# A change to a kernel

A Trainium2 kernel in Tile. Each change is traced through the code before it is run; then its result is given, and at the end why.

## The inputs

From the reference program:

~~~python
D_MODEL = 1024
BATCH = 1
SEQ = 256
DEPTH = 2
D_CONV = D_MODEL
CONV_GROUPS = 8
SHORT_CONV_K = 3
D_RNN = D_MODEL
RNN_HEADS = 4
RNN_HEAD_DIM = D_RNN // RNN_HEADS
RNN_CONV_K = 4
LRU_C = 8.0
N_BRANCH = 2
D_FF = 2816
D_IN = 3 * D_CONV + 2 * D_RNN + N_BRANCH * D_MODEL
SPLITS = (D_CONV, 2 * D_CONV, 3 * D_CONV, 3 * D_CONV + D_RNN, 3 * D_CONV + 2 * D_RNN)
ALPHA = (2.0 * DEPTH) ** 0.25
BETA = (8.0 * DEPTH) ** -0.25
LN_EPS = 1e-5
kernel_name = "hybrid_shortconv_rglru_macaron_deepnorm"
_drawn_inputs = setup_inputs
def setup_inputs(seed: int = 0) -> dict:
    key = jax.random.key(seed)
    ks = jax.random.split(key, 20)
    f32 = jnp.float32
    nrm = lambda k, shape, scale: jax.random.normal(k, shape, f32) * scale
    x = jax.random.normal(ks[0], (BATCH, SEQ, D_MODEL), f32)
    w_in = nrm(ks[1], (DEPTH, D_MODEL, D_IN), D_MODEL ** -0.5)
    b_merge = nrm(ks[2], (DEPTH, N_BRANCH * D_MODEL), 0.1)
    sc_w = nrm(ks[3], (DEPTH, SHORT_CONV_K, D_CONV), SHORT_CONV_K ** -0.5)
    rc_w = nrm(ks[4], (DEPTH, RNN_CONV_K, D_RNN), RNN_CONV_K ** -0.5)
    rc_b = nrm(ks[5], (DEPTH, D_RNN), 0.02)
    rg_w = nrm(ks[6], (DEPTH, 2, RNN_HEADS, RNN_HEAD_DIM, RNN_HEAD_DIM), RNN_HEAD_DIM ** -0.5)
    rg_b = nrm(ks[7], (DEPTH, 2, D_RNN), 0.1)
    u = jax.random.uniform(ks[8], (DEPTH, D_RNN), f32, 0.9, 0.999)
    s_a = u ** (1.0 / LRU_C)
    a_param = jnp.log(s_a) - jnp.log1p(-s_a)
    w_out_conv = nrm(ks[9], (DEPTH, D_CONV, D_MODEL), D_CONV ** -0.5)
    w_out_rnn = nrm(ks[10], (DEPTH, D_RNN, D_MODEL), D_RNN ** -0.5)
    w_o = nrm(ks[11], (DEPTH, D_MODEL, D_MODEL), BETA * D_MODEL ** -0.5)
    ffn_w1 = nrm(ks[12], (DEPTH, 2, D_MODEL, 2 * D_FF), D_MODEL ** -0.5)
    ffn_w2 = nrm(ks[13], (DEPTH, 2, D_FF, D_MODEL), BETA * D_FF ** -0.5)
    ln_g = 1.0 + nrm(ks[14], (DEPTH, 3, D_MODEL), 0.02)
    ln_b = nrm(ks[15], (DEPTH, 3, D_MODEL), 0.02)
    return {"x": x, "w_in": w_in, "b_merge": b_merge, "sc_w": sc_w, "rc_w": rc_w,
            "rc_b": rc_b, "rg_w": rg_w, "rg_b": rg_b, "a_param": a_param,
            "w_out_conv": w_out_conv, "w_out_rnn": w_out_rnn, "w_o": w_o,
            "ffn_w1": ffn_w1, "ffn_w2": ffn_w2, "ln_g": ln_g, "ln_b": ln_b}
def setup_inputs(seed=0):
    import zlib
    import numpy as np
    out = dict(_drawn_inputs(seed))
    spreads = {}
    factors = {'b_merge': 5.035, 'rc_b': 3.927, 'rg_b': 8.0}
    for name, (base, spread) in spreads.items():
        noise = np.random.default_rng([zlib.crc32(name.encode()), seed]).standard_normal(out[name].shape)
        drawn = base * np.exp(spread * noise) if base else spread * noise
        out[name] = __import__('jax').numpy.asarray(drawn.astype(out[name].dtype))
    for name, factor in factors.items():
        out[name] = (out[name] * factor).astype(out[name].dtype)
    return out
~~~

## The kernel

This version passes the check below.

~~~python
import math
from contextlib import ExitStack
import concourse.bass as bass
import concourse.tile as tile
from concourse import mybir
from concourse.masks import make_identity
from concourse._compat import with_exitstack
F32 = mybir.dt.float32
F32R = mybir.dt.float32r
AF = mybir.ActivationFunctionType
ALU = mybir.AluOpType
P = 128
NBUF = 6
NRAW = 4
NSLOT = 22
LAG = 3
LOOK = 6
NFILL = 2
MIX = [
    (t.rstrip("0123"), int(t[-1]) if t[-1].isdigit() else 0)
    for t in (
        "x0 c0 x1 v0 x2 b0 rg0 x3 c1 rg1 v1 rg2 b1 rg3 sqrt c2 v2 b2 c3 v3 b3 lru0 gb0 lru1 "
        "wc0 wc1 wc2 lru2 wc3 ga0 ga1 lru3 ga2 ga3 y0 y1 y2 y3 gb1 gb2 gb3 wr0 wr1 wr2 wr3"
    ).split()
]
class Unit:
    def __init__(self, srcs, shape):
        self.srcs, self.shape = srcs, shape
@with_exitstack
def trunk_kernel(
    ctx: ExitStack,
    tc: tile.TileContext,
    x: bass.AP,
    w_in: bass.AP,
    b_merge: bass.AP,
    sc_w: bass.AP,
    rc_w: bass.AP,
    rc_b: bass.AP,
    rg_w: bass.AP,
    rg_b: bass.AP,
    a_param: bass.AP,
    w_out_conv: bass.AP,
    w_out_rnn: bass.AP,
    w_o: bass.AP,
    ffn_w1: bass.AP,
    ffn_w2: bass.AP,
    ln_g: bass.AP,
    ln_b: bass.AP,
    out: bass.AP,
):
    nc = tc.nc
    _, S, D = x.shape
    DEPTH = w_in.shape[0]
    DFF = ffn_w2.shape[2]
    NT = S // P
    KD = D // P
    KF = DFF // P
    NPF = KF // 2
    ALPHA = (2.0 * DEPTH) ** 0.25
    EPS = 1e-5
    GC = math.sqrt(2.0 / math.pi)
    NPAIR = KD // 2
    const = ctx.enter_context(tc.tile_pool(name="const", bufs=1))
    praw = ctx.enter_context(tc.tile_pool(name="praw", bufs=NRAW))
    phi = ctx.enter_context(tc.tile_pool(name="phi", bufs=NBUF))
    plo = ctx.enter_context(tc.tile_pool(name="plo", bufs=NBUF))
    act = ctx.enter_context(tc.tile_pool(name="act", bufs=NSLOT))
    small = ctx.enter_context(tc.tile_pool(name="small", bufs=4))
    pw = ctx.enter_context(tc.tile_pool(name="pw", bufs=8, space=bass.MemoryType.PSUM))
    def slot(name, dt=F32):
        return act.tile([P, 2, S], dt, tag="s", name=name)
    def bank(name):
        return pw.tile([P, 512], F32, tag="w", name=name)
    def f(ap):
        return ap.bitcast(F32)
    ident = const.tile([P, P], F32, name="ident")
    xtok = const.tile([P, NT, D], F32, name="xtok")
    xh = const.tile([P, KD, S], F32R, name="xh")
    xl = const.tile([P, KD, S], F32R, name="xl")
    gB = const.tile([P, D], F32, name="gB")
    bB = const.tile([P, D], F32, name="bB")
    NV = 13 * KD
    O_BM, O_SC, O_RC, O_RB, O_RG, O_A = 0, 2 * KD, 5 * KD, 9 * KD, 10 * KD, 12 * KD
    vec = const.tile([P, DEPTH, NV], F32, name="vec")
    hbm = const.tile([P, DEPTH, 2 * KD], F32, name="hbm")
    hrg = const.tile([P, DEPTH, 2 * KD], F32, name="hrg")
    sp2 = const.tile([P, DEPTH, KD], F32, name="sp2")
    tiny = const.tile([P, 1], F32, name="tiny")
    mhalf = const.tile([P, 1], F32, name="mhalf")
    def load_x(hh):
        for t in range(NT):
            cols = slice(hh * 512, (hh + 1) * 512)
            nc.sync.dma_start(out=xtok[:, t, cols], in_=x[0, t * P : (t + 1) * P, cols])
    rows = []
    def load_vectors():
        for l in range(DEPTH):
            r = const.tile([NV, P], F32, name=f"rows{l}")
            for src, o, n in (
                (b_merge[l], O_BM, 2 * KD),
                (sc_w[l].rearrange("k d -> (k d)"), O_SC, 3 * KD),
                (rc_w[l].rearrange("k d -> (k d)"), O_RC, 4 * KD),
                (rc_b[l], O_RB, KD),
                (rg_b[l].rearrange("k d -> (k d)"), O_RG, 2 * KD),
                (a_param[l], O_A, KD),
            ):
                nc.sync.dma_start(out=r[o : o + n, :], in_=src.rearrange("(r p) -> r p", p=P))
            rows.append(r)
    def vectors_pe():
        ps = bank("vps")
        for l in range(DEPTH):
            nc.tensor.transpose(ps[:, l * NV : (l + 1) * NV], rows[l], ident[:NV, :NV])
        nc.scalar.copy(vec.rearrange("p l v -> p (l v)"), ps[:, : DEPTH * NV])
    def vectors_post():
        nc.vector.tensor_scalar_mul(hbm, vec[:, :, O_BM : O_BM + 2 * KD], 0.5)
        nc.vector.tensor_scalar_mul(hrg, vec[:, :, O_RG : O_RG + 2 * KD], 0.5)
        a = vec[:, :, O_A : O_A + KD]
        shp = [P, DEPTH, KD]
        t = {n: const.tile(shp, F32, name=f"sp_{n}") for n in ("na", "e", "base", "d", "q", "acc")}
        nc.vector.scalar_tensor_tensor(t["na"], a, -1.0, a, op0=ALU.mult, op1=ALU.min)
        nc.gpsimd.memset(t["base"], math.e)
        nc.gpsimd.tensor_tensor(t["e"], t["base"], t["na"], op=ALU.pow)
        nc.vector.tensor_scalar_add(t["d"], t["e"], 2.0)
        nc.vector.reciprocal(t["d"], t["d"])
        nc.vector.tensor_mul(t["d"], t["d"], t["e"])
        nc.vector.tensor_mul(t["q"], t["d"], t["d"])
        nc.vector.tensor_scalar_mul(t["acc"], t["q"], 1.0 / 19)
        for n in (17, 15, 13, 11, 9, 7, 5, 3):
            nc.vector.scalar_tensor_tensor(
                t["acc"], t["acc"], 1.0 / n, t["q"], op0=ALU.add, op1=ALU.mult
            )
        nc.vector.scalar_tensor_tensor(t["acc"], t["acc"], 1.0, t["d"], op0=ALU.add, op1=ALU.mult)
        nc.vector.tensor_scalar(t["na"], a, -1.0, 0.0, op0=ALU.mult, op1=ALU.max)
        nc.vector.scalar_tensor_tensor(
            t["na"], t["acc"], 2.0, t["na"], op0=ALU.mult, op1=ALU.add
        )
        nc.vector.tensor_scalar_mul(sp2, t["na"], 2.0)
    units = []
    def unit(srcs, shape):
        units.append(Unit(srcs, shape))
        return units[-1]
    def unit_a(w, c0):
        return unit([(0, w[:, c0 : c0 + 256].rearrange("(k p) c -> p k c", p=P))], (KD, 256))
    def unit_b(w, q):
        return unit([(0, w[q * 256 : (q + 1) * 256, :].rearrange("(k p) c -> p k c", p=P))], (2, D))
    def unit_half(parts, h):
        n = 512 // len(parts)
        srcs = []
        for i, (w, c0) in enumerate(parts):
            s = w[h * 512 : (h + 1) * 512, c0 : c0 + n].rearrange("(k p) c -> p k c", p=P)
            srcs.append((i * n, s))
        return unit(srcs, (4, 512))
    def emit_unit(u, parts=1, first=False):
        raw = praw.tile([P, 2048], F32, tag="raw", name="raw")
        hi = phi.tile([P, 2048], F32R, tag="hi", name="hi")
        lo = plo.tile([P, 2048], F32R, tag="lo", name="lo")
        view = lambda t: t.rearrange("p (a b) -> p a b", b=u.shape[-1])
        n, m = u.shape[0] // parts, 2048 // parts
        for i in range(parts):
            for c0, src in u.srcs:
                nc.sync.dma_start(
                    out=view(raw)[:, i * n : (i + 1) * n, c0 : c0 + src.shape[-1]], in_=src[:, i * n : (i + 1) * n, :]
                )
            part = slice(i * m, (i + 1) * m)
            (nc.vector.tensor_copy if first else nc.scalar.copy)(hi[:, part], raw[:, part])
            nc.vector.tensor_sub(lo[:, part], raw[:, part], f(hi[:, part]))
        u.h, u.l = view(hi), view(lo)
    def mm(ps, lhs, rhs, first, last):
        nc.tensor.matmul(ps, lhs, rhs, start=first, stop=last)
    def mm_cols(ps, u, c, xs, first=True, last=True):
        for k, ah, al in xs:
            mm(ps, u.h[:, k, c : c + P], ah, first and k == xs[0][0], False)
        for k, ah, al in xs:
            mm(ps, u.h[:, k, c : c + P], al, False, False)
        for k, ah, al in xs:
            mm(ps, u.l[:, k, c : c + P], ah, False, last and k == xs[-1][0])
    def split(name, v):
        h, lo = slot(name + "h", F32R), slot(name + "l", F32R)
        nc.scalar.copy(h, v)
        nc.vector.tensor_sub(lo, v, f(h))
        return h, lo
    steps = []
    def step(pe=None, post=None, free=0, need=()):
        steps.append((pe, post, free, need))
    def x_pairs():
        return [(k, xh[:, k, :], xl[:, k, :]) for k in range(KD)]
    def transpose_x(t, hh):
        ps = bank("xT")
        for i in range(4):
            c = 4 * hh + i
            nc.tensor.transpose(ps[:, i * P : (i + 1) * P], xtok[:, t, c * P : (c + 1) * P], ident)
        v = ps.rearrange("p (k s) -> p k s", s=P)
        dh = xh[:, 4 * hh : 4 * hh + 4, t * P : (t + 1) * P]
        dl = xl[:, 4 * hh : 4 * hh + 4, t * P : (t + 1) * P]
        nc.scalar.copy(dh, v)
        nc.vector.tensor_sub(dl, v, f(dh))
    def load_gb(l, n):
        nc.sync.dma_start(out=gB, in_=ln_g[l, n : n + 1, :].broadcast_to([P, D]))
        nc.sync.dma_start(out=bB, in_=ln_b[l, n : n + 1, :].broadcast_to([P, D]))
    def layer_norm(t, acc, c, last):
        st = small.tile([P, len(acc), 6], F32, tag="st", name="st")
        mv = small.tile([P, 2], F32, tag="mv", name="mv")
        rs = small.tile([P, 1], F32, tag="rs", name="rs")
        z = xtok[:, t, :]
        for i, (c0, n, ps) in enumerate(acc):
            zc = z[:, c0 : c0 + n]
            nc.vector.scalar_tensor_tensor(zc, ps, c, zc, op0=ALU.mult, op1=ALU.add)
            nc.vector.bn_stats(st[:, i, :], zc)
        nc.vector.bn_aggr(mv, st)
        nc.vector.tensor_scalar_add(rs, mv[:, 1:2], EPS)
        nc.gpsimd.tensor_tensor(rs, rs, mhalf, op=ALU.pow)
        for hh in range(2):
            s_ = slice(hh * 512, (hh + 1) * 512)
            nc.vector.scalar_tensor_tensor(z[:, s_], z[:, s_], mv[:, 0:1], gB[:, s_], op0=ALU.subtract, op1=ALU.mult)
            nc.vector.scalar_tensor_tensor(z[:, s_], z[:, s_], rs, bB[:, s_], op0=ALU.mult, op1=ALU.add)
            if last:
                nc.sync.dma_start(out=out[0, t * P : (t + 1) * P, s_], in_=z[:, s_])
            elif t == 0:
                transpose_x(t, hh)
    def form_b(us, stat, c, l, n, last):
        Q = len(us)
        cuts = [[(0, 512), (512, 512)] for _ in range(NT)]
        if last:
            cuts[NT - 1] = [(0, 256), (256, 256), (512, 256), (768, 256)]
        acc = {}
        def pe(q, t, i):
            c0, n_ = cuts[t][i]
            if q == 0:
                acc[t, i] = bank("acc")[:, :n_]
            for kk in range(2):
                sh, sl = stat(q, kk, t)
                wh, wl = us[q].h[:, kk, c0 : c0 + n_], us[q].l[:, kk, c0 : c0 + n_]
                mm(acc[t, i], sh, wh, q == 0 and kk == 0, False)
                mm(acc[t, i], sl, wh, False, False)
                mm(acc[t, i], sh, wl, False, q == Q - 1 and kk == 1)
        for q in range(Q - LAG):
            step(lambda q=q: [pe(q, t, i) for t in range(NT) for i in range(len(cuts[t]))],
                 (lambda: load_gb(l, n)) if q == 0 else None, 1, [us[q]])
        for t in range(NT):
            for i in range(len(cuts[t])):
                for q in range(Q - LAG, Q):
                    free = int(t == NT - 1 and i == len(cuts[t]) - 1)
                    step(lambda q=q, t=t, i=i: pe(q, t, i), None, free, [us[q]])
            step(None, lambda t=t: layer_norm(t, [(*cuts[t][i], acc[t, i]) for i in range(len(cuts[t]))], c, last))
    def filler(us, post, tokens_first):
        ps = {}
        nb = len(us) // 2
        def pe(t, b, h):
            if h == 0:
                ps[t, b] = bank("fill")
            u, p_, o = us[2 * b + h], ps[t, b], t * P
            ks = [4 * h + kk for kk in range(4)]
            for kk, k in enumerate(ks):
                mm(p_, xh[:, k, o : o + P], u.h[:, kk, :], k == 0, False)
            for kk, k in enumerate(ks):
                mm(p_, xl[:, k, o : o + P], u.h[:, kk, :], False, False)
            for kk, k in enumerate(ks):
                mm(p_, xh[:, k, o : o + P], u.l[:, kk, :], False, k == KD - 1)
        order = [(t, b, h) for t in range(NT) for b in range(nb) for h in range(2)]
        if not tokens_first:
            order = [(t, b, h) for b in range(nb) for h in range(2) for t in range(NT)]
        for i, (t, b, h) in enumerate(order):
            if tokens_first and i == len(order) // 2:
                step(lambda: (transpose_x(1, 0), transpose_x(1, 1)))
            if not tokens_first and (t, b, h) in ((0, 0, 0), (0, 0, 1)):
                step(lambda h=h: [transpose_x(t, h) for t in range(NT)])
            step(lambda t=t, b=b, h=h: pe(t, b, h), (lambda t=t, b=b: post(t, b, ps[t, b])) if h == 1 else None,
                 int(t == 1), [us[2 * b + h]])
        step(None, lambda: nc.scalar.mul(xtok, xtok, ALPHA))
    def ffn(l, i, n, last):
        w1, w2 = ffn_w1[l, i], ffn_w2[l, i]
        hs = {}
        fill = [unit_half([(w1, 256 * b), (w1, DFF + 256 * b)], h) for b in range(NFILL) for h in range(2)]
        ga, up = {}, {}
        for j in range(NFILL, NPF):
            ga[j] = unit_a(w1, 256 * j)
            up[j] = unit_a(w1, DFF + 256 * j)
        us = [unit_b(w2, q) for q in range(NPF)]
        def swish(g, u, shape, name):
            v = slot(name)
            o = v.rearrange("p a b -> p (a b)")[:, : shape]
            nc.scalar.activation(o, g, AF.Tanh, scale=0.5)
            nc.vector.scalar_tensor_tensor(o, o, 1.0, g, op0=ALU.add, op1=ALU.mult)
            nc.vector.tensor_mul(o, o, u)
            return v
        tok = {}
        def post_fill(t, b, ps):
            tok[t, b] = swish(ps[:, 0:256], ps[:, 256:512], 256, "hf")
        filler(fill, post_fill, (l, i) != (0, 0))
        def fill_transposes(b):
            ps = bank("hT")
            h, lo = slot("h0h", F32R), slot("h0l", F32R)
            for t in range(NT):
                v = tok[t, b].rearrange("p a b -> p (a b)")
                for c in range(2):
                    nc.tensor.transpose(ps[:, c * S + t * P : c * S + (t + 1) * P], v[:, c * P : (c + 1) * P], ident)
            p3 = ps.rearrange("p (c s) -> p c s", s=S)
            nc.scalar.copy(h, p3)
            nc.vector.tensor_sub(lo, p3, f(h))
            hs[b] = h, lo
        banks = {}
        def pe(j, which, u):
            b = bank("gu")
            banks[j, which] = b
            for c in range(2):
                mm_cols(b[:, c * S : (c + 1) * S], u, c * P, x_pairs())
        def post(j):
            v = swish(banks[j, 0], banks[j, 1], 512, "hv")
            hs[j] = split("h", v)
        for j in range(NFILL, NPF):
            step(lambda j=j: pe(j, 0, ga[j]), None, 1, [ga[j]])
            if j == NFILL:
                for b in range(NFILL):
                    step(lambda b=b: fill_transposes(b))
            step(lambda j=j: pe(j, 1, up[j]), lambda j=j: post(j), 1, [up[j]])
        form_b(us, lambda q, kk, t: [v[:, kk, t * P : (t + 1) * P] for v in hs[q]], 0.25, l, n, last)
    def mixer(l, n):
        w = w_in[l]
        fill = [unit_half([(w, 3 * D + 512 * b)], h) for b in range(2) for h in range(2)]
        cols = {"c": (w, D), "v": (w, 2 * D), "b": (w, 0), "y": (w, 4 * D), "ga": (w, 5 * D), "gb": (w, 6 * D),
                "wc": (w_out_conv[l], 0), "wr": (w_out_rnn[l], 0)}
        U = {}
        for key, j in MIX:
            if key in cols:
                U[key, j] = unit_a(cols[key][0], cols[key][1] + 256 * j)
            elif (key, j) == ("rg", 0):
                for g in range(2):
                    U["rg", g] = unit(
                        [(0, rg_w[l, g].rearrange("h (i p) j -> p (h i) j", p=P))], (2 * NPAIR, 256)
                    )
        us = [unit_b(w_o[l], q) for q in range(NPAIR)]
        V = lambda o, c: vec[:, l, o + c : o + c + 1]
        T = {}
        B = {}
        def post_fill(t, b, ps):
            T["xt", t, b] = slot("xt").rearrange("p a b -> p (a b)")
            nc.scalar.copy(T["xt", t, b], ps)
        filler(fill, post_fill, True)
        def x_transposes(j):
            B["x", j] = bank("x")
            for c in range(2):
                for t in range(NT):
                    o = (j % 2) * 256 + c * P
                    nc.tensor.transpose(
                        B["x", j][:, c * S + t * P : c * S + (t + 1) * P], T["xt", t, j // 2][:, o : o + P], ident
                    )
        def proj(key, j):
            b = bank(key)
            B[key, j] = b
            for c in range(2):
                mm_cols(b[:, c * S : (c + 1) * S], U[key, j], c * P, x_pairs())
        def ch(b, c):
            return b[:, c * S : (c + 1) * S]
        def post_x(j):
            ps, xc = B["x", j], slot("xc")
            for c in range(2):
                g = 2 * j + c
                nc.scalar.activation(
                    xc[:, c, :], ch(ps, c), AF.Identity, scale=V(O_RC + 3 * KD, g), bias=V(O_RB, g)
                )
                for d in (1, 2, 3):
                    nc.vector.scalar_tensor_tensor(
                        xc[:, c, d:], ch(ps, c)[:, : S - d], V(O_RC + (3 - d) * KD, g), xc[:, c, d:],
                        op0=ALU.mult, op1=ALU.add,
                    )
            T["xc", j] = xc
            T["xs", j] = split("xc", xc)
        def post_c(j):
            T["cs", j] = slot("cs")
            nc.scalar.copy(T["cs", j].rearrange("p a b -> p (a b)"), B["c", j])
        def post_v(j):
            cv, o = T["cs", j], slot("cvc")
            flat = cv.rearrange("p a b -> p (a b)")
            nc.vector.tensor_mul(flat, flat, B["v", j])
            for c in range(2):
                g = 2 * j + c
                nc.scalar.activation(o[:, c, :], cv[:, c, :], AF.Copy, scale=V(O_SC + 2 * KD, g))
                for d in (1, 2):
                    nc.vector.scalar_tensor_tensor(
                        o[:, c, d:], cv[:, c, : S - d], V(O_SC + (2 - d) * KD, g), o[:, c, d:],
                        op0=ALU.mult, op1=ALU.add,
                    )
            T["cvc", j] = o
        def post_b(j):
            o = T["cvc", j].rearrange("p a b -> p (a b)")
            nc.vector.tensor_mul(o, o, B["b", j])
            T["yc", j] = split("yc", T["cvc", j])
        def rg(g, hd):
            b = bank("rg")
            B["rg", g] = b
            h, lo = T["xs", hd]
            for c in range(2):
                mm_cols(ch(b, c), U["rg", g], c * P, [(2 * hd + i, h[:, i, :], lo[:, i, :]) for i in range(2)])
        def post_rg(hd):
            ti, s = slot("ti"), slot("s")
            for c in range(2):
                ck = 2 * hd + c
                nc.scalar.activation(
                    ti[:, c, :], ch(B["rg", 0], c), AF.Tanh, scale=0.5, bias=hrg[:, l, ck : ck + 1]
                )
            for c in range(2):
                ck = 2 * hd + c
                nc.scalar.activation(
                    s[:, c, :], ch(B["rg", 1], c), AF.Tanh, scale=0.5, bias=hrg[:, l, KD + ck : KD + ck + 1]
                )
            for c in range(2):
                ck = 2 * hd + c
                sp = sp2[:, l, ck : ck + 1]
                nc.scalar.activation(s[:, c, :], s[:, c, :], AF.Tanh, scale=sp, bias=sp)
            xc = T["xc", hd]
            nc.vector.scalar_tensor_tensor(xc, ti, 1.0, xc, op0=ALU.add, op1=ALU.mult)
            T["s", hd] = s
        def sqrt_all():
            for hd in range(NPAIR):
                T["y", hd] = slot("y")
                nc.scalar.activation(T["y", hd], T["s", hd], AF.Sqrt, bias=tiny)
        def lru(hd):
            s, y, e = T["s", hd], T["y", hd], T["xc", hd]
            d, q, a = slot("d"), slot("q"), slot("a")
            nc.scalar.activation(q, y, AF.Square)
            nc.vector.scalar_tensor_tensor(d, s, 1.0, y, op0=ALU.add, op1=ALU.mult)
            nc.vector.reciprocal(d, d)
            nc.vector.tensor_add(q, q, s)
            nc.vector.tensor_mul(q, q, d)
            nc.scalar.activation(a, q, AF.Square)
            nc.vector.scalar_tensor_tensor(a, s, 1.0, a, op0=ALU.add, op1=ALU.mult)
            nc.scalar.activation(a, a, AF.Copy, scale=-0.5, bias=1.0)
            nc.vector.tensor_mul(q, q, e)
            nc.vector.tensor_copy(q[:, :, 0:1], e[:, :, 0:1])
            for c in range(2):
                nc.vector.tensor_tensor_scan(d[:, c, :], a[:, c, :], q[:, c, :], 0.0, op0=ALU.mult, op1=ALU.add)
            T["h", hd] = d
        def post_y(j):
            ps, v = B["y", j], slot("gv")
            o = v.rearrange("p a b -> p (a b)")
            nc.scalar.activation(o, ps, AF.Square)
            nc.scalar.activation(o, o, AF.Copy, scale=0.044715, bias=1.0)
            nc.vector.tensor_mul(o, o, ps)
            nc.scalar.activation(o, o, AF.Tanh, scale=GC)
            nc.vector.scalar_tensor_tensor(o, o, 1.0, ps, op0=ALU.add, op1=ALU.mult)
            nc.vector.tensor_mul(v, v, T["h", j])
            T["yr", j] = split("yr", v)
        def gate(key, j, o):
            t = slot(key)
            for c in range(2):
                ck = o + 2 * j + c
                nc.scalar.activation(
                    t[:, c, :], ch(B[key, j], c), AF.Tanh, scale=0.5, bias=hbm[:, l, ck : ck + 1]
                )
            T[key, j] = t
        def out_proj(key, src, j):
            b = bank(key)
            B[key, j] = b
            xs = [(k, T[src, k // 2][0][:, k % 2, :], T[src, k // 2][1][:, k % 2, :]) for k in range(KD)]
            for c in range(2):
                for part in (xs[: KD - 2], xs[KD - 2 :]):
                    mm_cols(ch(b, c), U[key, j], c * P, part, part[0][0] == 0, part[0][0] > 0)
        def post_wc(j):
            T["ya", j] = slot("ya")
            nc.scalar.copy(T["ya", j].rearrange("p a b -> p (a b)"), B["wc", j])
        def post_ga(j):
            gate("ga", j, 0)
            y = T["ya", j]
            nc.vector.scalar_tensor_tensor(y, T["ga", j], 1.0, y, op0=ALU.add, op1=ALU.mult)
        def post_gb(j):
            gate("gb", j, KD)
        def post_wr(j):
            m = T["gb", j]
            t = m.rearrange("p a b -> p (a b)")
            nc.vector.scalar_tensor_tensor(t, t, 1.0, B["wr", j], op0=ALU.add, op1=ALU.mult)
            nc.vector.scalar_tensor_tensor(m, m, 0.25, T["ya", j], op0=ALU.mult, op1=ALU.add)
            T["m", j] = split("m", m)
        post = {"x": post_x, "c": post_c, "v": post_v, "b": post_b, "rg": post_rg, "y": post_y, "wc": post_wc,
                "ga": post_ga, "gb": post_gb, "wr": post_wr}
        for key, j in MIX:
            after = lambda key=key, j=j: post[key](j)
            if key == "sqrt":
                step(None, sqrt_all)
            elif key == "lru":
                step(None, lambda j=j: lru(j))
            elif key == "x":
                step(lambda j=j: x_transposes(j), after)
            elif key == "rg":
                step(lambda j=j: (rg(0, j), rg(1, j)), after, 2 * int(j == NPAIR - 1), [U["rg", 0], U["rg", 1]])
            elif key in ("wc", "wr"):
                src = {"wc": "yc", "wr": "yr"}[key]
                step(lambda key=key, j=j, src=src: out_proj(key, src, j), after, 1, [U[key, j]])
            else:
                step(lambda key=key, j=j: proj(key, j), after, 1, [U[key, j]])
        form_b(us, lambda q, kk, t: [v[:, kk, t * P : (t + 1) * P] for v in T["m", q]], 0.5, l, n, False)
    for l in range(DEPTH):
        ffn(l, 0, 0, False)
        mixer(l, 1)
        ffn(l, 1, 2, l == DEPTH - 1)
    nc.scalar.preload_act_table(AF.Tanh)
    make_identity(nc, ident)
    nc.vector.memset(tiny, 1e-30)
    nc.vector.memset(mhalf, -0.5)
    for hh in range(2):
        load_x(hh)
        emit_unit(units[hh], 2, hh == 0)
    done, freed = 2, 0
    for i, (pe, post, free, need) in enumerate(steps):
        while done < min(len(units), freed + LOOK):
            emit_unit(units[done])
            done += 1
        if pe:
            pe()
        if post:
            post()
        freed += free
        if i == 8:
            load_vectors()
        if i == 16:
            vectors_pe()
            vectors_post()
_INS = ["x", "w_in", "b_merge", "sc_w", "rc_w", "rc_b", "rg_w", "rg_b", "a_param",
        "w_out_conv", "w_out_rnn", "w_o", "ffn_w1", "ffn_w2", "ln_g", "ln_b"]
_OUTS = [((1, 256, 1024), "float32")]
def kernel(**inputs):
    import numpy as _np
    import concourse.bacc as _bacc
    import concourse.tile as _tile
    from concourse import mybir as _mybir
    from concourse.bass_utils import run_bass_kernel_spmd as _run
    nc = _bacc.Bacc("TRN2", target_bir_lowering=False, num_devices=1)
    arrays, args = {}, []
    for name in _INS:
        a = _np.ascontiguousarray(inputs[name])
        arrays[f"in_{name}_dram"] = a
        args.append(nc.dram_tensor(f"in_{name}_dram", a.shape, _mybir.dt.from_np(a.dtype), kind="ExternalInput").ap())
    for i, (shape, dtype) in enumerate(_OUTS):
        dt = _mybir.dt.from_np(_np.dtype(dtype))
        args.append(nc.dram_tensor(f"out_{i}_dram", shape, dt, kind="ExternalOutput").ap())
    with _tile.TileContext(nc) as tc:
        trunk_kernel(tc, *args)
    r = _run(nc, [arrays], core_ids=[0])
    got = tuple(r.results[0][f"out_{i}_dram"] for i in range(len(_OUTS)))
    return got[0]
~~~

## The check

Each version is built for the chip and then run in the instruction-level simulator with its race detector on. The run must end, and the outputs must be finite and agree with the reference within bounds. A version can fail by a data race, a semaphore race, a deadlock, NaN or inf, wrong values, a read of memory that it has not written, or a refusal by the build. The simulator fills memory that was never written with NaN and refuses most reads of bytes that still belong to an earlier tile. Tile gives a tile its slot at its first write; tiles of one tag take their slots in the order in which the code first writes them, while other ready work may be reordered; a deadlock over slots is found when the kernel is built.

## Change 1, to the kernel above

~~~diff
--- before.py
+++ after.py
@@ -12,7 +12,7 @@
 P = 128
 NBUF = 6
 NRAW = 4
-NSLOT = 22
+NSLOT = 14
 LAG = 3
 LOOK = 6
 NFILL = 2
@@ -77,6 +77,8 @@
     xtok = const.tile([P, NT, D], F32, name="xtok")
     xh = const.tile([P, KD, S], F32R, name="xh")
     xl = const.tile([P, KD, S], F32R, name="xl")
+    yh = const.tile([P, KD, S], F32R, name="yh")
+    yl = const.tile([P, KD, S], F32R, name="yl")
     gB = const.tile([P, D], F32, name="gB")
     bB = const.tile([P, D], F32, name="bB")
     NV = 13 * KD
@@ -173,8 +175,11 @@
             mm(ps, u.h[:, k, c : c + P], al, False, False)
         for k, ah, al in xs:
             mm(ps, u.l[:, k, c : c + P], ah, False, last and k == xs[-1][0])
-    def split(name, v):
-        h, lo = slot(name + "h", F32R), slot(name + "l", F32R)
+    def split(name, v, j=NPAIR):
+        if j < NPAIR:
+            h, lo = yh[:, 2 * j : 2 * j + 2, :], yl[:, 2 * j : 2 * j + 2, :]
+        else:
+            h, lo = slot(name + "h", F32R), slot(name + "l", F32R)
         nc.scalar.copy(h, v)
         nc.vector.tensor_sub(lo, v, f(h))
         return h, lo
@@ -305,7 +310,7 @@
                 mm_cols(b[:, c * S : (c + 1) * S], u, c * P, x_pairs())
         def post(j):
             v = swish(banks[j, 0], banks[j, 1], 512, "hv")
-            hs[j] = split("h", v)
+            hs[j] = split("h", v, NPF - 1 - j)
         for j in range(NFILL, NPF):
             step(lambda j=j: pe(j, 0, ga[j]), None, 1, [ga[j]])
             if j == NFILL:
@@ -383,7 +388,7 @@
         def post_b(j):
             o = T["cvc", j].rearrange("p a b -> p (a b)")
             nc.vector.tensor_mul(o, o, B["b", j])
-            T["yc", j] = split("yc", T["cvc", j])
+            T["yc", j] = split("yc", T["cvc", j], j)
         def rg(g, hd):
             b = bank("rg")
             B["rg", g] = b
@@ -438,7 +443,7 @@
             nc.scalar.activation(o, o, AF.Tanh, scale=GC)
             nc.vector.scalar_tensor_tensor(o, o, 1.0, ps, op0=ALU.add, op1=ALU.mult)
             nc.vector.tensor_mul(v, v, T["h", j])
-            T["yr", j] = split("yr", v)
+            T["yr", j] = split("yr", v, j)
         def gate(key, j, o):
             t = slot(key)
             for c in range(2):
@@ -450,10 +455,10 @@
         def out_proj(key, src, j):
             b = bank(key)
             B[key, j] = b
-            xs = [(k, T[src, k // 2][0][:, k % 2, :], T[src, k // 2][1][:, k % 2, :]) for k in range(KD)]
-            for c in range(2):
-                for part in (xs[: KD - 2], xs[KD - 2 :]):
-                    mm_cols(ch(b, c), U[key, j], c * P, part, part[0][0] == 0, part[0][0] > 0)
+            xs = [(k, yh[:, k, :], yl[:, k, :]) for k in range(KD)]
+            for c in range(2):
+                for part in (xs,) if src == "yc" else (xs[: KD - 2], xs[KD - 2 :]):
+                    mm_cols(ch(b, c), U[key, j], c * P, part, part[0][0] == 0, part[-1][0] == KD - 1)
         def post_wc(j):
             T["ya", j] = slot("ya")
             nc.scalar.copy(T["ya", j].rearrange("p a b -> p (a b)"), B["wc", j])
~~~

### Trace

1. Hunks in order.
- `NSLOT` 22 to 14: slots of tag "s" in pool `act`, 2 KiB per partition each.
- New const tiles `yh`, `yl`, `[128, 8, 256]` F32R, 8 KiB each.
- `split` gains `j`; for `j < 4` it writes chunks `2j, 2j+1` of `yh`/`yl` instead of two slots.
- FFN `post`: `split("h", v, NPF - 1 - j)`.
- `post_b` and `post_y` pass `j`.
- `out_proj` reads `yh`/`yl` directly; one part for "yc"; new stop expression.

2. Space. Removed 8 × 2 KiB = 16 KiB, added 2 × 8 KiB = 16 KiB. The SBUF total is unchanged. Operands: ScalarE and VectorE write F32R slices in SBUF, TensorE reads them; dim 0 stays the partition.

3. FFN indices. DFF = 2816, KF = 22, NPF = 11, j = 2..10. The argument is 10 − j: j=2 gives 8, j=6 gives 4 (slots), j=7 gives 3 (chunks 6,7), j=8 gives 2, j=9 gives 1, j=10 gives 0. The four pairs are disjoint, each written in `post(j)` before `form_b` reads `hs[q]`.

4. FFN slot count. All `hs` stay live until `form_b`, which is traced after the last `pe(10, 1)`. In slots: `hs[0..6]`, 7 × 2 = 14 tiles, exactly NSLOT. `swish` also needs `v = slot(name)`. Does this mean 15 slots? The passing code held `hs[0..10]` = 22 with NSLOT 22, plus `hv`, so the constant disagrees with a naive count in the same way and has to be resolved.

5. The old count. At `post(10)`: 20 `hs` tiles live, `hv` takes the 21st, `h` the 22nd, `lo` wants a 23rd while `hv` is its input. It must wait for a release. The release comes from `form_b`: `pe(0, t, i)` reads only `hs[0]` and `us[0]`, needs 4 `acc` banks (6 when `last`), and afterwards frees `hs[0]`. This can run ahead of `post(10)` as reordered ready work, provided its banks and weights can be first-written. All `gu` banks of tag "w" come earlier in code and are written by matmuls that do not depend on `post(10)`: at that point banks (10,0), (10,1) are written, then released once `swish` has run. So one missing slot at the very last `post` was recovered through `form_b` q=0.

6. The new count, trip by trip. After `post(5)`: `hs[0..5]` = 12 live. `post(6)`: `hv` 13, `h` 14, `lo` needs a 15th while `nc.vector.tensor_sub(lo, v, f(h))` reads `v`. No "s" tile is free: `tok` tiles were released after `fill_transposes`, already counted out. The shortage now falls at j=6, not at the last trip.

7. Can `form_b` q=0 rescue it here? Its first write `acc[t, i] = bank("acc")` is of tag "w", and tiles of one tag are first written in code order, so it follows the first writes of all `gu` banks for j=7..10: 8 banks.
- Banks (6,0), (6,1) are released by `swish` of `post(6)`, which has its `hv`. Older banks are free too.
- j=7..10 take 2 banks each: 8 of `bufs=8`. All can be allocated; their weights `ga`, `up` flow through `phi`/`plo`, each freed after its matmuls.
- Each is released only by `swish` in `post(j)`, whose `hv` is tag "s" and comes in code after `lo` of `post(6)`. It cannot be first-written before that `lo`.
- So `acc` wants a ninth bank while 8 are held by `gu`.

8. The cycle. `lo` of `post(6)` waits for a free "s" slot. The 14 holders are `hs[0..5]` and `h` of j=6 (released by `form_b` matmuls) and `hv` of j=6 (released by `lo` itself). `form_b` matmuls wait for an `acc` bank. A bank frees only through `post(7..10)`, whose `hv` waits behind `lo` of `post(6)`. Nothing breaks it.

9. Recheck of the 12. `hs[0]`, `hs[1]` come from `fill_transposes`: `slot("h0h", F32R), slot("h0l", F32R)`, unchanged, 4 tiles. `hs[2..5]` via `split` with arguments 8, 7, 6, 5, none `< NPAIR`, 8 tiles. For j=6 the argument is 4 and `4 < 4` is false, so slots are taken. All tags are "s". The count stands. Even granting `lo` a slot, 14 would be live and `hv` of j=7 would have none until `form_b`, with 8 `gu` banks again unreleasable. This arises in `ffn(0, 0, ...)`, the first block traced.

10. Early trip of the same FFN, for an earlier fault: four `tok` tiles, then `h0h`/`h0l` for b=0 (6), two `tok` released, b=1 (6), then 4 live. Well under 14.

11. Mixer, `yh`/`yl` reuse. Order in MIX: b0..b3 write chunks 0..7 as "yc"; wc0..wc3 read all 8 after b3; y0..y3 overwrite after wc3; wr0..wr3 read after y3; the next FFN overwrites at j=7 after wr3. Each read sees the intended writer, and Tile draws the write-after-read edges from tile access history. The first mixer's b0 overwrites `hs[10]` only after the reads in `form_b`, traced earlier.

12. Matmul flags. "yc": one part, k=0..7, first true, last true. "yr": part k=0..5 has first true, last `5 == 7` false; part k=6,7 has first false, last true. For c=1 the start clears the bank's written-bits after group c=0 is complete; the Trainium skill, PSUM — Partial Sum Buffer, states that this clears bits and not data, so the c=0 columns survive. The sums are right.

13. Mixer slot pressure with 14 is also tight (after `sqrt`: 4 `xc`, 4 `s`, 4 `y` = 12, plus `cs`/`cvc`, then `d, q, a` in `lru0` make 15 with `q`, `a`, `y` all live). It may be a second shortage, but it lies later than step 8 and is not followed further.

14. Weighing. Space, indices, flags and data order in the mixer close. The slot shortage at `post(6)` in the first FFN forms a cycle between tag "s" and tag "w" that holds on every schedule given first-write order per tag. The mixer shortage ranks second. The forecast is a deadlock over slots, found when the kernel is built.

Verdict before the run: it deadlocks (chance of passing: 5 in 100).

### Result

The version deadlocked.

~~~text
DeadlockException: Deadlock detected!
Tile hl_963 (needed by I-965, InstTensorTensor from kernel.py::184) is waiting for a slot of tag 's' of pool 'act' (bufs=14); all of that tag's slots are held by h0h_388, h0h_397, h0l_389, h0l_398, hh_458, hh_576, hh_726, hh_844, hh_962, hl_459, hl_577, hl_727, hl_845, hv_958.
Tile acc_1436 (needed by I-1437, InstMatmult from kernel.py::170) is waiting for a slot of tag 'w' of pool 'pw' (bufs=8); all of that tag's slots are held by gu_1027, gu_1088, gu_1143, gu_1204, gu_1259, gu_1320, gu_1375, gu_972.
Tile hi_1467 (needed by I-1470, InstTensorCopy from kernel.py::166) is waiting for a slot of tag 'hi' (without tag= or offset=, a tile's tag is its name) of pool 'phi' (bufs=6); all of that tag's slots are held by hi_1138, hi_1199, hi_1254, hi_1315, hi_1370, hi_1431.
Tile raw_1586 (needed by I-1589, InstDMACopy from kernel.py::162) is waiting for a slot of tag 'raw' (without tag= or offset=, a tile's tag is its name) of pool 'praw' (bufs=4); all of that tag's slots are held by raw_1466, raw_1496, raw_1526, raw_1556.
If the tiles on a line above must be live at the same time, raise bufs= for their tag or give some of them another tag.
  line 539, in kernel: with _tile.TileContext(nc) as tc:
~~~

## Trying a fix

Step 8 found this cycle. Its `lo` is `hl_963`, refused all 14 "s" slots, `hv_958` and `hh_962` included; its ninth bank is `acc_1436`, refused by eight `gu` tiles. The repair must move the shortage to `post(10)`, so `yh`/`yl` should take the early pairs.

~~~diff
--- before.py
+++ after.py
@@ -311,5 +311,5 @@
         def post(j):
             v = swish(banks[j, 0], banks[j, 1], 512, "hv")
-            hs[j] = split("h", v, NPF - 1 - j)
+            hs[j] = split("h", v, j - NFILL)
         for j in range(NFILL, NPF):
             step(lambda j=j: pe(j, 0, ga[j]), None, 1, [ga[j]])
~~~

Pairs 2 to 5 go to `yh`/`yl`. At `post(10)` slots hold pairs 0, 1 and 6 to 9, twelve tiles, plus `hv` and `h`; `lo` waits for `form_b` q=0 to free `hs[0]`, as in the passing kernel, with no `gu` bank left to write. The risk is the mixer: `v2`, `v3`, `lru0` and `lru2` reach exactly 14, since `y` is released before `a` is written. Space is unchanged, so passing is likely. Chance of passing: 90 in 100.

The patched version passed the check.

The run confirms that the build finds no slot deadlock and the outputs agree; the patched version was not run on a chip. The patch cures the fault and keeps all of `NSLOT = 14`. At `post(10)`, `lo` still waits for `form_b`. "The repair must move the shortage" is too strong: by the count a fifteenth slot would remove it, if its 2 KiB fitted in SBUF. By the count, pairs 3 to 6 in `yh`/`yl` would serve as well.

## Why change 1 failed

The deciding rule is Tile's, as the check states it: tiles of one tag are first written in code order. A later tile therefore cannot pass a blocked one of its own tag, even when its write would lead to the release that the blocked one needs.

The unchanged kernel also ran one slot short, but only in the last `post`. There no `gu` bank remained to be written, so the first step of `form_b` could get its banks and free `hs[0]`.

On a chip. The build stops while the instructions are being ordered, so no program exists and nothing reaches a chip.

The trace in hindsight. The forecast before the first run was right, and steps 6 to 8 decided it. Step 5 identified the release that the patched version again relies on. In step 9, `hv` of j=7 lacks a slot only if `lo` is granted one of the 14; a fifteenth slot would be left for that `hv` once `hv` of j=6 is released.

Step 13 is false in "make 15 with `q`, `a`, `y` all live". The last read of `y` is `nc.vector.scalar_tensor_tensor(d, s, 1.0, y, ...)`, before `a` is first written. The `cs` and `cvc` tiles are released by then too. The count in `lru0` is 12 + `q` + `d` = 14, and `a` then takes the slot of `y`.

Step 14's "The mixer shortage ranks second" falls with it. The patched version keeps the same mixer at `NSLOT = 14` and builds, so that second fault does not exist.

To carry over. When a tag's `bufs` is cut or the set of its live tiles changes, count live slots trip by trip and find the trip at which the tag first runs short. Then check whether the instruction that would free a slot waits for a later tile of the same tag, or for a tile of another tag whose slots are all held by tiles whose release waits on the blocked one.
